# A change to a kernel

A Trainium2 kernel in Tile. Each change is traced through the code before it is run; then its result is given, and at the end why.

## The inputs

From the reference program:

~~~python
D_MODEL = 2048
BATCH = 1
SEQ = 512
DEPTH = 1
POOL_WIDTH = D_MODEL // 2
POOL_WINDOWS = (2, 4, 8, 16)
POOL_GROUPS = len(POOL_WINDOWS)
POOL_GROUP_DIM = POOL_WIDTH // POOL_GROUPS
SB_HEAD_DIM = 128
SB_HEADS = (D_MODEL // 2) // SB_HEAD_DIM
SB_WIDTH = SB_HEADS * SB_HEAD_DIM
N_BRANCHES = 2
IN_WIDTH = POOL_WIDTH + 3 * SB_WIDTH + N_BRANCHES * D_MODEL
D_FF = 4 * D_MODEL
Q_BLOCK = 128
N_MOD = 6
EPS = 1e-6
kernel_name = "hybrid_pool_stickbreak_gated_block"
_drawn_inputs = setup_inputs
def setup_inputs(seed: int = 0) -> dict:
    key = jax.random.key(seed)
    ks = jax.random.split(key, 20)
    f32 = jnp.float32
    L = DEPTH
    def nrm(k, shape, fan_in, gain=1.0):
        return jax.random.normal(k, shape, f32) * (gain * fan_in ** -0.5)
    return {
        "x": jax.random.normal(ks[0], (BATCH, SEQ, D_MODEL), f32),
        "c": jax.random.normal(ks[1], (BATCH, D_MODEL), f32),
        "w_ada": nrm(ks[2], (L, D_MODEL, N_MOD * D_MODEL), D_MODEL, 0.5),
        "b_ada": 0.02 * jax.random.normal(ks[3], (L, N_MOD * D_MODEL), f32),
        "norm1_w": 1.0 + 0.05 * jax.random.normal(ks[4], (L, D_MODEL), f32),
        "w_in": nrm(ks[5], (L, D_MODEL, IN_WIDTH), D_MODEL),
        "q_norm_w": 1.0 + 0.05 * jax.random.normal(ks[6], (L, SB_HEAD_DIM), f32),
        "k_norm_w": 1.0 + 0.05 * jax.random.normal(ks[7], (L, SB_HEAD_DIM), f32),
        "w_pool": nrm(ks[8], (L, POOL_GROUPS, POOL_GROUP_DIM, POOL_GROUP_DIM), POOL_GROUP_DIM),
        "pool_scale": 1.0 + 0.1 * jax.random.normal(ks[9], (L, POOL_WIDTH), f32),
        "w_a_up": nrm(ks[10], (L, POOL_WIDTH, D_MODEL), POOL_WIDTH),
        "w_b_up": nrm(ks[11], (L, SB_WIDTH, D_MODEL), SB_WIDTH),
        "w_o": nrm(ks[12], (L, D_MODEL, D_MODEL), D_MODEL),
        "norm2_w": 1.0 + 0.05 * jax.random.normal(ks[13], (L, D_MODEL), f32),
        "w_ff1": nrm(ks[14], (L, D_MODEL, D_FF), D_MODEL),
        "w_ff2": nrm(ks[15], (L, D_FF, D_MODEL), D_FF),
    }
def setup_inputs(seed=0):
    import zlib
    import numpy as np
    out = dict(_drawn_inputs(seed))
    spreads = {}
    factors = {'norm1_w': 5.35, 'q_norm_w': 8.0, 'k_norm_w': 8.0, 'pool_scale': 3.803, 'norm2_w': 8.0}
    for name, (base, spread) in spreads.items():
        noise = np.random.default_rng([zlib.crc32(name.encode()), seed]).standard_normal(out[name].shape)
        drawn = base * np.exp(spread * noise) if base else spread * noise
        out[name] = __import__('jax').numpy.asarray(drawn.astype(out[name].dtype))
    for name, factor in factors.items():
        out[name] = (out[name] * factor).astype(out[name].dtype)
    return out
~~~

## The kernel

This version passes the check below.

~~~python
import math
from collections import deque
from contextlib import ExitStack
import concourse.bass as bass
import concourse.tile as tile
from concourse import mybir
from concourse.masks import make_identity
from concourse._compat import with_exitstack
F32 = mybir.dt.float32
F32R = mybir.dt.float32r
AF = mybir.ActivationFunctionType
ALU = mybir.AluOpType
PSUM = bass.MemoryType.PSUM
P = 128
T = 512
D = 2048
KT = D // P
NT = T // P
NH = 8
HD = 128
EPS = 1e-6
WINDOWS = (2, 4, 8, 16)
Q0, K0, V0, GA0, GB0 = 1024, 2048, 3072, 4096, 6144
SLOTS = 66
RAW = 4
SPLIT = 5
STAGGER = 9
BLOCKS = (1, 1, 2, 2, 2, 4, 4)
def f(ap):
    return ap.bitcast(F32)
class Item:
    def __init__(self, go, load=None, prep=None, takes=False, frees=False, ticks=0):
        self.go, self.load, self.prep, self.takes, self.frees, self.ticks = go, load, prep, takes, frees, ticks
def spread(main, side, upto=1.0):
    out, n = [], max(1, int(len(main) * upto))
    done = 0
    for i, m in enumerate(main):
        out.append(m)
        want = min(len(side), -(-len(side) * (i + 1) // n))
        out += side[done:want]
        done = want
    return out + side[done:]
def pin_order(tc):
    last = {}
    for ins in list(tc.nc.cur_bb.bb.instructions):
        if type(ins).__name__.startswith("Bass"):
            continue
        if ins.engine in last:
            tc.add_manual_dep(ins, last[ins.engine].name,
                              mybir.DependencyInfo(mybir.DependencyClass.NoSync, mybir.DependencyReason.DATA),
                              reason="program order")
        last[ins.engine] = ins
@with_exitstack
def block_kernel(ctx: ExitStack, tc: tile.TileContext, x, c, w_ada, b_ada, norm1_w, w_in, q_norm_w,
                 k_norm_w, w_pool, pool_scale, w_a_up, w_b_up, w_o, norm2_w, w_ff1, w_ff2, out):
    nc = tc.nc
    x, out = x[0], out[0]
    w_ada, b_ada, w_in, w_pool, w_a_up, w_b_up, w_o, w_ff1, w_ff2 = (
        a[0] for a in (w_ada, b_ada, w_in, w_pool, w_a_up, w_b_up, w_o, w_ff1, w_ff2))
    const = ctx.enter_context(tc.tile_pool(name="const", bufs=1))
    wp = ctx.enter_context(tc.tile_pool(name="wp", bufs=RAW))
    sl = ctx.enter_context(tc.tile_pool(name="sl", bufs=SLOTS))
    acc = ctx.enter_context(tc.tile_pool(name="acc", bufs=4, space=PSUM))
    misc = ctx.enter_context(tc.tile_pool(name="misc", bufs=1, space=PSUM))
    count = [0]
    def name_of(name):
        count[0] += 1
        return f"{name}_{count[0]}"
    def slot(dtype=F32, name="t"):
        return sl.tile([P, T], dtype, tag="slot", name=name_of(name))
    turn = [0]
    def accum():
        turn[0] += 1
        more = phase["banks"]
        if turn[0] % (4 + more) < 4:
            return acc.tile([P, T], F32, tag="acc", name=name_of("ps"))
        return ps_pool().tile([P, T], F32, tag="more", name=name_of("ps"))
    def misc_ps():
        return misc.tile([P, T], F32, tag="misc", name=name_of("pm"))
    def split_into(src, hi, lo, scale=None):
        if scale is None:
            nc.scalar.activation(hi, src, AF.Copy)
            nc.vector.tensor_tensor(lo, src, f(hi), op=ALU.subtract)
        else:
            nc.scalar.activation(hi, src, AF.Copy, scale=scale)
            nc.vector.scalar_tensor_tensor(lo, src, scale, f(hi), op0=ALU.mult, op1=ALU.subtract)
    def split(src, name="s", scale=None):
        hi, lo = slot(F32R, name + "h"), slot(F32R, name + "l")
        split_into(src, hi, lo, scale)
        return hi, lo
    def newton(v, r, t):
        nc.vector.tensor_tensor(t, r, r, op=ALU.mult)
        nc.vector.tensor_tensor(t, t, v, op=ALU.mult)
        nc.vector.tensor_scalar(t, t, -0.5, 1.5, op0=ALU.mult, op1=ALU.add)
        nc.vector.tensor_tensor(r, r, t, op=ALU.mult)
    def rsqrt_table(v, r):
        nc.scalar.activation(r, v, AF.Ln)
        nc.scalar.activation(r, r, AF.Exp, scale=-0.5)
    ident = const.tile([P, P], F32, name="ident")
    make_identity(nc, ident)
    ones = const.tile([P, P], F32, name="ones")
    nc.gpsimd.memset(ones, 1.0)
    ones_r = const.tile([P, P], F32R, name="ones_r")
    nc.vector.tensor_copy(ones_r, ones)
    tri_f = const.tile([P, P], F32, name="tri_f")
    nc.gpsimd.affine_select(out=tri_f, in_=ones, pattern=[[-1, P]], compare_op=ALU.is_gt, fill=0.0,
                            base=0, channel_multiplier=1)
    tri = const.tile([P, P], F32R, name="tri")
    nc.vector.tensor_copy(tri, tri_f)
    rcount = const.tile([P, 16], F32, name="rcount")
    for i in range(16):
        nc.gpsimd.memset(rcount[:, i:i + 1], 1.0 / (i + 1))
    phase = {"sb": None, "ps": None, "banks": 0}
    def open_pools(sb=None, ps=None, banks=0):
        phase["banks"], turn[0] = banks, 0
        for kind, args in (("sb", sb), ("ps", ps)):
            if phase[kind] is not None:
                phase[kind][0].close()
                phase[kind] = None
            if args is not None:
                name, bufs = args
                stack = ExitStack()
                kw = {} if kind == "sb" else {"space": PSUM}
                phase[kind] = (stack, stack.enter_context(tc.tile_pool(name=name, bufs=bufs, **kw)))
    def sb_pool():
        return phase["sb"][1]
    def ps_pool():
        return phase["ps"][1]
    open_pools(("xp", 1), ("st", 3))
    def start_ps():
        return ps_pool().tile([P, T], F32, tag="st", name=name_of("st"))
    va = sb_pool().tile([P, P], F32, name="va")
    vb = sb_pool().tile([P, P], F32, name="vb")
    rows = lambda v: v.rearrange("(a p) -> a p", p=P)
    nc.scalar.dma_start(vb[0:16, :], rows(c[0]))
    nc.scalar.dma_start(vb[16:17, :], q_norm_w)
    nc.scalar.dma_start(vb[17:18, :], k_norm_w)
    nc.scalar.dma_start(vb[18:26, :], rows(pool_scale[0]))
    nc.scalar.dma_start(va[0:96, :], rows(b_ada))
    nc.scalar.dma_start(va[96:112, :], rows(norm1_w[0]))
    nc.scalar.dma_start(va[112:128, :], rows(norm2_w[0]))
    xs = []
    for t in range(NT):
        xs.append(sb_pool().tile([P, D], F32, name=f"x{t}"))
        nc.sync.dma_start(xs[t], x[t * P:(t + 1) * P, :])
    vaT = const.tile([P, P], F32, name="vaT")
    vbT = const.tile([P, 26], F32, name="vbT")
    pv = misc_ps()
    nc.tensor.transpose(pv[:, 0:26], vb[0:26, :], ident[0:26, 0:26])
    nc.vector.tensor_copy(vbT, pv[:, 0:26])
    pv = misc_ps()
    nc.tensor.transpose(pv[:, 0:P], va, ident)
    nc.vector.tensor_copy(vaT, pv[:, 0:P])
    baT, n1T, n2T = vaT[:, 0:96], vaT[:, 96:112], vaT[:, 112:128]
    psT = vbT[:, 18:26]
    sc = const.tile([P, KT], F32, name="sc")
    nc.scalar.activation(sc, vbT[:, 0:16], AF.Sigmoid)
    nc.vector.tensor_tensor(sc, sc, vbT[:, 0:16], op=ALU.mult)
    scz = const.tile([P, KT, 32], F32, name="scz")
    nc.gpsimd.memset(scz, 0.0)
    nc.vector.tensor_copy(scz[:, :, 0:1], sc.rearrange("p (k o) -> p k o", o=1))
    wqk = const.tile([P, 1], F32, name="wqk")
    nc.vector.scalar_tensor_tensor(wqk, vbT[:, 16:17], 1.0 / math.sqrt(HD), vbT[:, 17:18],
                                   op0=ALU.mult, op1=ALU.mult)
    a1, sh1, a2, sh2 = (const.tile([P, KT], F32, name=n) for n in ("a1", "sh1", "a2", "sh2"))
    def rms_rows(ssq, name):
        rv, rr, rt = (const.tile([P, NT], F32, name=name + n) for n in "vrt")
        nc.vector.tensor_reduce(rv, ssq, axis=mybir.AxisListType.X, op=ALU.add)
        nc.vector.tensor_scalar(rv, rv, 1.0 / D, EPS, op0=ALU.mult, op1=ALU.add)
        rsqrt_table(rv, rr)
        newton(rv, rr, rt)
        diag = slot(name="diag")
        for t in range(NT):
            nc.vector.tensor_scalar(diag[:, t * P:(t + 1) * P], ident, rr[:, t:t + 1], None, op0=ALU.mult)
        pr = misc_ps()
        nc.tensor.matmul(pr, lhsT=ones, rhs=diag, start=True, stop=True)
        rb = slot(name="rb")
        nc.vector.tensor_copy(rb, pr)
        return rb
    def raw_tile():
        return wp.tile([P, 2 * T], F32, tag="raw", name=name_of("raw"))
    def load_raw(w, k0, nk, c0, width):
        raw = raw_tile()
        r = w[k0 * P:(k0 + nk) * P, :]
        view = raw[:, 0:nk * width].rearrange("p (a n) -> p a n", n=width)
        runs = (c0,) if isinstance(c0, int) else c0
        n = width // len(runs)
        for i, cc in enumerate(runs):
            nc.sync.dma_start(view[:, :, i * n:(i + 1) * n], r[:, cc:cc + n].rearrange("(a p) n -> p a n", p=P))
        return raw
    def split_tiles():
        return (wp.tile([P, T], F32R, tag="whi", name=name_of("whi"), bufs=SPLIT),
                wp.tile([P, T], F32R, tag="wlo", name=name_of("wlo"), bufs=SPLIT))
    def products(ps, lh, ll, rh, rl, start, stop):
        nc.tensor.matmul(ps, lhsT=lh, rhs=rh, start=start, stop=False)
        nc.tensor.matmul(ps, lhsT=lh, rhs=rl, start=False, stop=False)
        nc.tensor.matmul(ps, lhsT=ll, rhs=rh, start=False, stop=stop)
    def group(w, c0, act, evac, k_lo, k_hi, w_k0=0, token_major=False, ticks=1):
        ps, items = [None] * 4, []
        for k0 in range(k_lo, k_hi, 2):
            nk, cell = min(2, k_hi - k0), {}
            def load(k0=k0, nk=nk, cell=cell):
                cell["raw"] = load_raw(w, w_k0 + k0, nk, c0, T)
            for kk in range(nk):
                def prep(kk=kk, cell=cell):
                    cell[kk] = split_tiles()
                    split_into(cell["raw"][:, kk * T:(kk + 1) * T], *cell[kk])
                def go(k=k0 + kk, kk=kk, cell=cell):
                    wh, wl = cell[kk]
                    ah, al = act[k]
                    for i in range(4):
                        if k == k_lo:
                            ps[i] = accum()
                        cols = slice(i * P, (i + 1) * P)
                        if token_major:
                            products(ps[i], ah[:, cols], al[:, cols], wh, wl, k == k_lo, k == k_hi - 1)
                        else:
                            products(ps[i], wh[:, cols], wl[:, cols], ah, al, k == k_lo, k == k_hi - 1)
                        if k == k_hi - 1:
                            evac(i, ps[i])
                items.append(Item(go, load if kk == 0 else None, prep, kk == 0, kk == nk - 1, ticks))
        return items
    def do(fn, *args):
        return Item(lambda: fn(*args))
    def ada(section, k0, nk, finish, on_pe=False, extra=None):
        width = nk * P
        col0 = section * D + k0 * P
        per = min(KT, 2 * T // width)
        st, items = {}, []
        for c0 in range(0, KT, per):
            cell = {}
            def load(c0=c0, cell=cell):
                cell["raw"] = load_raw(w_ada, c0, per, col0, width)
            def go(c0=c0, cell=cell):
                if not st:
                    st["sum"] = start_ps() if on_pe else slot(name="ada")
                s = st["sum"]
                for kk in range(per):
                    k = c0 + kk
                    raw = cell["raw"][:, kk * width:(kk + 1) * width]
                    if on_pe:
                        j = k % 4
                        nc.tensor.matmul(s[32 * j:32 * (j + 1), 0:width], lhsT=scz[:, k, :], rhs=raw,
                                         start=k < 4, stop=k >= KT - 4, tile_position=(0, 32 * j),
                                         skip_group_check=True)
                    elif k == 0:
                        nc.vector.tensor_scalar(s[:, 0:width], raw, sc[:, 0:1], None, op0=ALU.mult)
                    else:
                        nc.vector.scalar_tensor_tensor(s[:, 0:width], raw, sc[:, k:k + 1], s[:, 0:width],
                                                       op0=ALU.mult, op1=ALU.add)
            if on_pe:
                items.append(Item(go, load, takes=True, frees=True))
            else:
                items.append(Item(None, load, go, takes=True, frees=True))
        def end():
            s = st["sum"]
            if on_pe:
                part = slot(name="ada")
                nc.scalar.activation(part[:, 0:width], s[:, 0:width], AF.Copy)
                s = part
            finish(s)
        items.append(Item(end, extra) if on_pe else Item(None, extra, end))
        return items
    def ada_columns(section, k0, nk, dest, norm=None, on_pe=False):
        def finish(s):
            pr = misc_ps()
            for j in range(nk):
                nc.tensor.matmul(pr[:, j:j + 1], lhsT=s[:, j * P:(j + 1) * P], rhs=ones[:, 0:1],
                                 start=True, stop=True)
            bias = baT[:, section * KT + k0:section * KT + k0 + nk]
            o = dest[:, k0:k0 + nk]
            if norm is None:
                nc.vector.tensor_tensor(o, pr[:, 0:nk], bias, op=ALU.add)
            else:
                nc.vector.scalar_tensor_tensor(o, pr[:, 0:nk], 1.0, bias, op0=ALU.add, op1=ALU.add)
                nc.vector.tensor_tensor(o, o, norm[:, k0:k0 + nk], op=ALU.mult)
        return ada(section, k0, nk, finish, on_pe)
    def ada_rows(section, kb, dest):
        col0, cell = section * D + kb * T, {}
        def load():
            cell["b"] = slot(name="brow")
            nc.sync.dma_start(cell["b"][0:1, :], b_ada[col0:col0 + T].rearrange("(o n) -> o n", o=1))
        def finish(s):
            nc.vector.tensor_tensor(s[0:1, :], s[0:1, :], cell["b"][0:1, :], op=ALU.add)
            sh, sl_ = split(s, "adr")
            pr = misc_ps()
            nc.tensor.matmul(pr, lhsT=ones_r, rhs=sh, start=True, stop=False)
            nc.tensor.matmul(pr, lhsT=ones_r, rhs=sl_, start=False, stop=True)
            dest[kb] = slot(name="gate")
            nc.scalar.activation(dest[kb], pr, AF.Copy)
        return ada(section, 4 * kb, 4, finish, extra=load)
    side, waiting = [], deque()
    clock = {"now": 0, "next": 0}
    def tick():
        clock["now"] += 1
        if waiting and clock["now"] >= clock["next"] and waiting[0][0]():
            _, makers, gap = waiting.popleft()
            side.extend(m() for m in makers)
            clock["next"] = clock["now"] + gap
        for g in list(side):
            try:
                next(g)
            except StopIteration:
                side.remove(g)
    def drain():
        while side or waiting:
            tick()
    def each(fn, args):
        def steps():
            for a in args:
                fn(a)
                yield
        return steps()
    h = [None] * KT
    xT = [slot(name="xT") for _ in range(KT)]
    ssq = const.tile([P, NT, 4], F32, name="ssq")
    for half in range(2):
        ts = (2 * half, 2 * half + 1)
        cols = slice(half * 256, half * 256 + 256)
        for t in ts:
            for j in range(4):
                nc.scalar.activation(slot(name="junk"), xs[t][:, j * T:(j + 1) * T], AF.Square,
                                     accum_out=ssq[:, t, j:j + 1])
        for k in range(0, KT, 2):
            pt = start_ps()
            for kk in range(2):
                for i, t in enumerate(ts):
                    o = kk * 256 + i * P
                    nc.tensor.transpose(pt[:, o:o + P], xs[t][:, (k + kk) * P:(k + kk + 1) * P], ident)
            nc.scalar.activation(xT[k][:, cols], pt[:, 0:256], AF.Copy)
            nc.vector.tensor_copy(xT[k + 1][:, cols], pt[:, 256:512])
    rb1 = rms_rows(ssq, "n1")
    def make_h(k):
        nc.vector.scalar_tensor_tensor(xT[k], xT[k], a1[:, k:k + 1], rb1, op0=ALU.mult, op1=ALU.mult)
        hh, hl = slot(F32R, "hh"), slot(F32R, "hl")
        nc.scalar.activation(hh, xT[k], AF.Identity, bias=sh1[:, k:k + 1])
        nc.vector.scalar_tensor_tensor(hl, xT[k], sh1[:, k:k + 1], f(hh), op0=ALU.add, op1=ALU.subtract)
        h[k] = (hh, hl)
    first = {n: [None] * 4 for n in ("qk0", "v0", "qk1", "v1")}
    plan = ((("qk0"), (Q0, K0), False), ("v0", V0, True), ("qk1", (Q0 + 256, K0 + 256), False),
            ("v1", V0 + 512, True))
    def add_up(tiles, begin):
        def evac(i, ps):
            if begin:
                tiles[i] = slot(name="sum")
                nc.scalar.activation(tiles[i], ps, AF.Copy)
            else:
                nc.vector.tensor_tensor(tiles[i], ps, tiles[i], op=ALU.add)
        return evac
    stream = []
    starts = [sum(BLOCKS[:b]) for b in range(len(BLOCKS))]
    def ada_block(b):
        k0, nk = starts[b], BLOCKS[b]
        return (ada_columns(1, k0, nk, a1, n1T, on_pe=True)
                + ada_columns(0, k0, nk, sh1, on_pe=nk < 4)
                + [do(make_h, k) for k in range(k0, k0 + nk)])
    stream += ada_block(0)
    for b, (k0, nk) in enumerate(zip(starts, BLOCKS)):
        main = []
        for n, cols, tm in plan:
            main += group(w_in, cols, h, add_up(first[n], b == 0), k0, k0 + nk, token_major=tm, ticks=0)
        stream += spread(main, ada_block(b + 1), 0.8) if b + 1 < len(BLOCKS) else main
    OFF = (0, 512, 1024, 896)
    W5 = 1280
    qk = {}
    vraw, vs = {}, {}
    kq = {}
    attn, attn_s = [None] * NH, [None] * NH
    def put(store, key):
        store[key] = [None] * 4
        def evac(i, ps):
            store[key][i] = slot(name="pr")
            nc.scalar.activation(store[key][i], ps, AF.Copy)
        return evac
    def split_v(g):
        vs[g] = [None] * NT
        def one(i):
            vs[g][i] = split(vraw[g][i], "v")
        return each(one, range(NT))
    def keys(p):
        st = kq[p] = {"k": [None, None]}
        kv, rk, kt = (const.tile([P, 8], F32, name=f"{n}{p}") for n in ("kv", "rk", "kt"))
        for i in range(2):
            sq = slot(name="ksq")
            nc.scalar.activation(sq, qk[p][2 + i], AF.Square)
            yield
            pk = misc_ps()
            for s in range(NT):
                nc.tensor.matmul(pk[:, s:s + 1], lhsT=sq[:, s * P:(s + 1) * P], rhs=ones[:, 0:1],
                                 start=True, stop=True)
            st["k"][i] = split(qk[p][2 + i], "k")
            yield
            nc.vector.tensor_scalar(kv[:, 4 * i:4 * i + 4], pk[:, 0:4], 1.0 / HD, EPS, op0=ALU.mult, op1=ALU.add)
        rsqrt_table(kv, rk)
        newton(kv, rk, kt)
        st["rk"] = rk
        yield
    def wide(dtype=F32, name="w"):
        return sb_pool().tile([P, W5], dtype, tag="at", name=name_of(name))
    def zps(name):
        return ps_pool().tile([P, 1536], F32, tag="z", name=name_of(name))
    def before_query(t):
        for s in range(NT):
            d = t[:, OFF[s]:OFF[s] + P]
            nc.gpsimd.affine_select(out=d, in_=d, pattern=[[1, P]], compare_op=ALU.is_gt, fill=0.0,
                                    base=0, channel_multiplier=-1)
    def head(p, i):
        hd = 2 * p + i
        g, hc = hd // 4, (hd % 4) * P
        span = [slice(OFF[s], OFF[s] + T - s * P) for s in range(NT)]
        q = qk[p][i]
        sq = slot(name="sq")
        nc.scalar.activation(sq, q, AF.Square)
        yield
        sqh, sql = split(sq, "sq")
        yield
        pq = misc_ps()
        nc.tensor.matmul(pq, lhsT=ones_r, rhs=sqh, start=True, stop=False)
        nc.tensor.matmul(pq, lhsT=ones_r, rhs=sql, start=False, stop=True)
        yield
        v, r = slot(name="qv"), slot(name="qr")
        nc.vector.tensor_scalar(v, pq, 1.0 / HD, EPS, op0=ALU.mult, op1=ALU.add)
        rsqrt_table(v, r)
        yield
        newton(v, r, sq)
        nc.vector.scalar_tensor_tensor(r, q, wqk, r, op0=ALU.mult, op1=ALU.mult)
        yield
        qh, ql = split(r, "qn")
        yield
        kh, kl = kq[p]["k"][i]
        z = zps("z")
        for s in range(NT):
            ks, ts = slice(s * P, (s + 1) * P), slice(s * P, T)
            products(z[:, span[s]], kh[:, ks], kl[:, ks], qh[:, ts], ql[:, ts], True, True)
        yield
        zs = wide(name="zs")
        for s in range(NT):
            nc.scalar.activation(zs[:, span[s]], z[:, span[s]], AF.Copy,
                                 scale=kq[p]["rk"][:, 4 * i + s:4 * i + s + 1])
        yield
        t1 = wide(name="t1")
        nc.scalar.activation(t1, zs, AF.Abs)
        yield
        nc.scalar.activation(t1, t1, AF.Exp, scale=-1.0)
        yield
        nc.scalar.activation(t1, t1, AF.Ln, bias=1.0)
        yield
        nl = wide(name="nl")
        nc.vector.scalar_tensor_tensor(nl, zs, 0.0, t1, op0=ALU.max, op1=ALU.add)
        nc.vector.scalar_tensor_tensor(zs, zs, 0.0, t1, op0=ALU.min, op1=ALU.subtract)
        before_query(nl)
        yield
        nh, nlo = wide(F32R, "nh"), wide(F32R, "nlo")
        split_into(nl, nh, nlo)
        yield
        suf = zps("suf")
        for s in range(NT):
            o = suf[:, span[s]]
            for j in range(s, NT):
                lhs, oo = tri if j == s else ones_r, o[:, (j - s) * P:]
                nc.tensor.matmul(oo, lhsT=lhs, rhs=nh[:, span[j]], start=j == s, stop=False)
                nc.tensor.matmul(oo, lhsT=lhs, rhs=nlo[:, span[j]], start=False, stop=j == NT - 1)
        yield
        nc.vector.tensor_tensor(zs, zs, suf[:, 0:W5], op=ALU.subtract)
        yield
        nc.scalar.activation(zs, zs, AF.Exp)
        before_query(zs)
        yield
        ah, al = wide(F32R, "ah"), wide(F32R, "al")
        split_into(zs, ah, al)
        yield
        po = misc_ps()
        for s in range(NT):
            vh, vl = vs[g][s]
            products(po[:, s * P:], vh[:, hc:hc + P], vl[:, hc:hc + P], ah[:, span[s]], al[:, span[s]],
                     s == 0, s == NT - 1)
        yield
        attn[hd] = slot(name="attn")
        nc.scalar.activation(attn[hd], po, AF.Copy)
        yield
    def after_start():
        open_pools(("at", 5), ("zps", 1))
        qk[0], qk[1], vraw[0], vraw[1] = (first[n] for n in ("qk0", "qk1", "v0", "v1"))
        for hd in range(NH):
            p, i = hd // 2, hd % 2
            makers = [lambda p=p, i=i: head(p, i)]
            if i == 0:
                makers.insert(0, lambda p=p: keys(p))
            if hd % 4 == 0:
                makers.insert(0, lambda g=hd // 4: split_v(g))
            waiting.append((lambda p=p: p in qk and qk[p][3] is not None, makers, STAGGER))
    stream.append(do(after_start))
    us, pieces = {}, [None] * 8
    yp = [None] * 8
    def pool_steps(g2):
        for i in range(4):
            u, w = us[g2][i], WINDOWS[2 * g2 + i // 2]
            cur, step = u, 1
            while step < w:
                nxt = slot(name="us")
                nc.vector.tensor_copy(nxt[:, 0:step], cur[:, 0:step])
                nc.vector.tensor_tensor(nxt[:, step:], cur[:, step:], cur[:, 0:T - step], op=ALU.add)
                cur, step = nxt, 2 * step
                if step in (4, 16):
                    yield
            pd = slot(name="pd")
            nc.vector.tensor_tensor(pd[:, 0:w - 1], cur[:, 0:w - 1], rcount[:, 0:w - 1], op=ALU.mult)
            nc.vector.tensor_tensor(pd[:, 0:w - 1], pd[:, 0:w - 1], u[:, 0:w - 1], op=ALU.subtract)
            nc.vector.scalar_tensor_tensor(pd[:, w - 1:], cur[:, w - 1:], 1.0 / w, u[:, w - 1:],
                                           op0=ALU.mult, op1=ALU.subtract)
            pieces[4 * g2 + i] = split(pd, "pd")
            yield
    def mix(g):
        cell = {}
        def load():
            cell["raw"] = load_raw(w_pool[g], 0, 2, 0, 256)
        def prep():
            cell["w"] = split_tiles()
            split_into(cell["raw"][:, 0:T], *cell["w"])
        def go():
            wh, wl = cell["w"]
            for e in range(2):
                pm = accum()
                for ci in range(2):
                    cols = slice(ci * 256 + e * P, ci * 256 + (e + 1) * P)
                    products(pm, wh[:, cols], wl[:, cols], *pieces[2 * g + ci], ci == 0, ci == 1)
                yp[2 * g + e] = split(pm, "yp", psT[:, 2 * g + e:2 * g + e + 1])
        return [Item(go, load, prep, True, True)]
    sig = {}
    def put_sig(kind, j):
        def evac(i, ps):
            s = sig[kind, 4 * j + i] = slot(name="sig")
            nc.scalar.activation(s, ps, AF.Sigmoid)
        return evac
    def win(cols, evac):
        return group(w_in, cols, h, evac, 0, KT)
    stream += win((Q0 + 512, K0 + 512), put(qk, 2))
    stream += win((Q0 + 768, K0 + 768), put(qk, 3))
    stream += win(0, put(us, 0))
    stream += win(512, put(us, 1))
    stream += win(GA0, put_sig("a", 0))
    stream.append(do(drain))
    merged, ms = [None] * KT, [None] * KT
    gate1, gate2 = [None] * 4, [None] * 4
    stream.append(do(lambda: open_pools(("mg", 1), ("pb", 3), 3)))
    def merged_tile(n):
        return sb_pool().tile([P, T], F32, name=f"merged_{n}")
    def put_ya(j):
        def evac(i, ps):
            n = 4 * j + i
            s = sig.pop(("a", n))
            if merged[n] is None:
                merged[n] = merged_tile(n)
            nc.vector.tensor_tensor(merged[n], ps, s, op=ALU.mult)
        return evac
    def put_ga(j):
        def evac(i, ps):
            n = 4 * j + i
            merged[n] = sig["a", n] = merged_tile(n)
            nc.scalar.activation(merged[n], ps, AF.Sigmoid)
        return evac
    def put_yb(j):
        def evac(i, ps):
            n = 4 * j + i
            s = sig.pop(("b", n))
            nc.vector.tensor_tensor(s, ps, s, op=ALU.mult)
            nc.vector.tensor_tensor(merged[n], merged[n], s, op=ALU.add)
        return evac
    def split_attn(i):
        attn_s[i] = split(attn[i], "at")
    def split_merged(n):
        ms[n] = split(merged[n], "ms")
    stream.append(do(lambda: side.append(pool_steps(0))))
    stream += win(GA0 + T, put_ga(1))
    stream.append(do(drain))
    stream += mix(0) + mix(1)
    stream.append(do(lambda: side.append(pool_steps(1))))
    stream += win(GA0 + 2 * T, put_ga(2))
    stream.append(do(drain))
    stream += mix(2) + mix(3)
    main = []
    main += win(GA0 + 3 * T, put_ga(3))
    for j in range(4):
        main += group(w_a_up, T * j, yp, put_ya(j), 0, 8)
    side_ada = []
    for kb in range(2):
        side_ada += ada_columns(4, 4 * kb, 4, a2, n2T)
        side_ada += ada_columns(3, 4 * kb, 4, sh2)
    stream += spread(main, side_ada)
    main = [do(lambda: side.append(each(split_attn, range(NH))))]
    for j in range(4):
        main += win(GB0 + T * j, put_sig("b", j))
        if j == 3:
            main.append(do(lambda: side.append(each(split_merged, range(12)))))
        main += group(w_b_up, T * j, attn_s, put_yb(j), 0, 8, ticks=2)
    side_ada = []
    for kb in range(4):
        side_ada += ada_rows(2, kb, gate1)
    for kb in range(2, 4):
        side_ada += ada_columns(4, 4 * kb, 4, a2, n2T)
        side_ada += ada_columns(3, 4 * kb, 4, sh2)
    stream += spread(main, side_ada, 0.9)
    stream.append(do(drain))
    stream += [do(split_merged, n) for n in range(12, 16)]
    x2 = [[None] * 4 for _ in range(NT)]
    x2T, h2 = [None] * KT, [None] * KT
    ssq2 = const.tile([P, NT, 4], F32, name="ssq2")
    def load_x2(j):
        def load():
            for t in range(NT):
                x2[t][j] = slot(name="x2")
                nc.sync.dma_start(x2[t][j], x[t * P:(t + 1) * P, T * j:T * (j + 1)])
        return Item(lambda: None, load)
    def put_o(j):
        def evac(t, ps):
            tmp = slot(name="wo")
            nc.vector.tensor_tensor(tmp, ps, gate1[j], op=ALU.mult)
            nc.vector.tensor_tensor(x2[t][j], x2[t][j], tmp, op=ALU.add)
            nc.scalar.activation(tmp, x2[t][j], AF.Square, accum_out=ssq2[:, t, j:j + 1])
        return evac
    def transpose_x2(k):
        pt = ps_pool().tile([P, T], F32, tag="pt", name=name_of("pt"))
        for t in range(NT):
            nc.tensor.transpose(pt[:, t * P:(t + 1) * P], x2[t][k // 4][:, k % 4 * P:(k % 4 + 1) * P], ident)
        x2T[k] = slot(name="x2T")
        nc.scalar.activation(x2T[k], pt, AF.Copy, scale=a2[:, k:k + 1])
    stream.append(do(lambda: open_pools(None, ("pt2", 3))))
    main = []
    for j in range(4):
        items = [load_x2(j)] + group(w_o, T * j, ms, put_o(j), 0, KT, token_major=True, ticks=0)
        if j:
            items[4:4] = [do(transpose_x2, k) for k in range(4 * j - 4, 4 * j)]
        main += items
    side_ada = []
    for kb in range(4):
        side_ada += ada_rows(5, kb, gate2)
    stream += spread(main, side_ada, 0.9)
    stream += [do(transpose_x2, k) for k in range(12, 16)]
    def second_norm():
        rb = rms_rows(ssq2, "n2")
        for k in range(KT):
            nc.vector.tensor_tensor(x2T[k], x2T[k], rb, op=ALU.mult)
            hh, hl = slot(F32R, "h2h"), slot(F32R, "h2l")
            nc.scalar.activation(hh, x2T[k], AF.Identity, bias=sh2[:, k:k + 1])
            nc.vector.scalar_tensor_tensor(hl, x2T[k], sh2[:, k:k + 1], f(hh), op0=ALU.add, op1=ALU.subtract)
            h2[k] = (hh, hl)
    stream.append(do(second_norm))
    HC = 8
    CHUNKS = 4 * KT // HC
    stream.append(do(lambda: open_pools(("hp", 2 * HC), ("pc", 3), 3)))
    def put_hidden(hid, j):
        def evac(i, ps):
            r = slot(name="relu")
            nc.scalar.activation(r, ps, AF.Relu)
            nc.vector.tensor_tensor(r, r, r, op=ALU.mult)
            hh, hl = (sb_pool().tile([P, T], F32R, tag="hid", name=name_of("hid")) for _ in range(2))
            split_into(r, hh, hl)
            hid[4 * j + i] = (hh, hl)
        return evac
    def put_out(ch, j):
        def evac(t, ps):
            tmp = slot(name="ff")
            nc.vector.tensor_tensor(tmp, ps, gate2[j], op=ALU.mult)
            nc.vector.tensor_tensor(x2[t][j], x2[t][j], tmp, op=ALU.add)
            if ch == CHUNKS - 1:
                nc.scalar.dma_start(out[t * P:(t + 1) * P, T * j:T * (j + 1)], x2[t][j])
        return evac
    for ch in range(CHUNKS):
        hid = [None] * HC
        for j in range(HC // 4):
            stream += group(w_ff1, (ch * HC + 4 * j) * P, h2, put_hidden(hid, j), 0, KT, ticks=0)
        for j in range(4):
            stream += group(w_ff2, T * j, hid, put_out(ch, j), 0, HC, ch * HC, token_major=True, ticks=0)
    loaded = taken = prepped = ahead = 0
    def load_next():
        nonlocal loaded, taken
        s = stream[loaded]
        if s.load:
            s.load()
            taken += s.takes
        loaded += 1
    def prep_next():
        nonlocal prepped, ahead, taken
        s = stream[prepped]
        if s.prep:
            s.prep()
            ahead += s.go is not None
            taken -= s.frees
        prepped += 1
    for i, it in enumerate(stream):
        while loaded <= i:
            load_next()
        while prepped <= i:
            prep_next()
        while loaded < len(stream) and (not stream[loaded].takes or taken < RAW):
            load_next()
        if it.go:
            it.go()
            ahead -= it.prep is not None
        if not it.prep:
            taken -= it.frees
        while prepped < loaded and ahead < SPLIT - 1:
            prep_next()
        for _ in range(it.ticks):
            tick()
    open_pools()
    pin_order(tc)
_INS = ["x", "c", "w_ada", "b_ada", "norm1_w", "w_in", "q_norm_w", "k_norm_w", "w_pool", "pool_scale",
        "w_a_up", "w_b_up", "w_o", "norm2_w", "w_ff1", "w_ff2"]
_OUTS = [((1, T, D), "float32")]
def kernel(**inputs):
    import numpy as _np
    import concourse.bacc as _bacc
    import concourse.tile as _tile
    from concourse import mybir as _mybir
    from concourse.bass_utils import run_bass_kernel_spmd as _run
    nc = _bacc.Bacc("TRN2", target_bir_lowering=False, num_devices=1)
    arrays, args = {}, []
    for name in _INS:
        a = _np.ascontiguousarray(inputs[name])
        arrays[f"in_{name}_dram"] = a
        args.append(nc.dram_tensor(f"in_{name}_dram", a.shape, _mybir.dt.from_np(a.dtype), kind="ExternalInput").ap())
    for i, (shape, dtype) in enumerate(_OUTS):
        dt = _mybir.dt.from_np(_np.dtype(dtype))
        args.append(nc.dram_tensor(f"out_{i}_dram", shape, dt, kind="ExternalOutput").ap())
    with _tile.TileContext(nc) as tc:
        block_kernel(tc, *args)
    r = _run(nc, [arrays], core_ids=[0])
    got = tuple(r.results[0][f"out_{i}_dram"] for i in range(len(_OUTS)))
    return got[0]
~~~

## The check

Each version is built for the chip and then run in the instruction-level simulator with its race detector on. The run must end, and the outputs must be finite and agree with the reference within bounds. A version can fail by a data race, a semaphore race, a deadlock, NaN or inf, wrong values, a read of memory that it has not written, or a refusal by the build. The simulator fills memory that was never written with NaN and refuses most reads of bytes that still belong to an earlier tile. Tile gives a tile its slot at its first write; tiles of one tag take their slots in the order in which the code first writes them, while other ready work may be reordered; a deadlock over slots is found when the kernel is built.

## Change 1, to the kernel above

~~~diff
--- before.py
+++ after.py
@@ -29,7 +29,7 @@
 def f(ap):
     return ap.bitcast(F32)
 class Item:
-    def __init__(self, go, load=None, prep=None, takes=False, frees=False, ticks=0):
+    def __init__(self, go, load=None, prep=None, takes=None, frees=None, ticks=0):
         self.go, self.load, self.prep, self.takes, self.frees, self.ticks = go, load, prep, takes, frees, ticks
 def spread(main, side, upto=1.0):
     out, n = [], max(1, int(len(main) * upto))
@@ -153,8 +153,10 @@
     nc.vector.tensor_copy(vaT, pv[:, 0:P])
     baT, n1T, n2T = vaT[:, 0:96], vaT[:, 96:112], vaT[:, 112:128]
     psT = vbT[:, 18:26]
+    log_exp = lambda: nc.scalar.preload_act_table_set("natural_log_exp_and_others")
     sc = const.tile([P, KT], F32, name="sc")
     nc.scalar.activation(sc, vbT[:, 0:16], AF.Sigmoid)
+    log_exp()
     nc.vector.tensor_tensor(sc, sc, vbT[:, 0:16], op=ALU.mult)
     scz = const.tile([P, KT, 32], F32, name="scz")
     nc.gpsimd.memset(scz, 0.0)
@@ -177,17 +179,18 @@
         rb = slot(name="rb")
         nc.vector.tensor_copy(rb, pr)
         return rb
-    def raw_tile():
-        return wp.tile([P, 2 * T], F32, tag="raw", name=name_of("raw"))
-    def load_raw(w, k0, nk, c0, width):
-        raw = raw_tile()
+    raw_free = {"wp": RAW, "rx": 0}
+    def load_raw(cell, w, k0, nk, c0, width):
+        cell["pool"] = "wp" if raw_free["wp"] > 0 else "rx"
+        raw_free[cell["pool"]] -= 1
+        pool = wp if cell["pool"] == "wp" else sb_pool()
+        raw = cell["raw"] = pool.tile([P, 2 * T], F32, tag="raw", name=name_of("raw"))
         r = w[k0 * P:(k0 + nk) * P, :]
         view = raw[:, 0:nk * width].rearrange("p (a n) -> p a n", n=width)
         runs = (c0,) if isinstance(c0, int) else c0
         n = width // len(runs)
         for i, cc in enumerate(runs):
             nc.sync.dma_start(view[:, :, i * n:(i + 1) * n], r[:, cc:cc + n].rearrange("(a p) n -> p a n", p=P))
-        return raw
     def split_tiles():
         return (wp.tile([P, T], F32R, tag="whi", name=name_of("whi"), bufs=SPLIT),
                 wp.tile([P, T], F32R, tag="wlo", name=name_of("wlo"), bufs=SPLIT))
@@ -200,7 +203,7 @@
         for k0 in range(k_lo, k_hi, 2):
             nk, cell = min(2, k_hi - k0), {}
             def load(k0=k0, nk=nk, cell=cell):
-                cell["raw"] = load_raw(w, w_k0 + k0, nk, c0, T)
+                load_raw(cell, w, w_k0 + k0, nk, c0, T)
             for kk in range(nk):
                 def prep(kk=kk, cell=cell):
                     cell[kk] = split_tiles()
@@ -218,7 +221,8 @@
                             products(ps[i], wh[:, cols], wl[:, cols], ah, al, k == k_lo, k == k_hi - 1)
                         if k == k_hi - 1:
                             evac(i, ps[i])
-                items.append(Item(go, load if kk == 0 else None, prep, kk == 0, kk == nk - 1, ticks))
+                items.append(Item(go, load if kk == 0 else None, prep,
+                                  cell if kk == 0 else None, cell if kk == nk - 1 else None, ticks))
         return items
     def do(fn, *args):
         return Item(lambda: fn(*args))
@@ -230,7 +234,7 @@
         for c0 in range(0, KT, per):
             cell = {}
             def load(c0=c0, cell=cell):
-                cell["raw"] = load_raw(w_ada, c0, per, col0, width)
+                load_raw(cell, w_ada, c0, per, col0, width)
             def go(c0=c0, cell=cell):
                 if not st:
                     st["sum"] = start_ps() if on_pe else slot(name="ada")
@@ -249,9 +253,9 @@
                         nc.vector.scalar_tensor_tensor(s[:, 0:width], raw, sc[:, k:k + 1], s[:, 0:width],
                                                        op0=ALU.mult, op1=ALU.add)
             if on_pe:
-                items.append(Item(go, load, takes=True, frees=True))
+                items.append(Item(go, load, takes=cell, frees=cell))
             else:
-                items.append(Item(None, load, go, takes=True, frees=True))
+                items.append(Item(None, load, go, takes=cell, frees=cell))
         def end():
             s = st["sum"]
             if on_pe:
@@ -347,6 +351,8 @@
             else:
                 nc.vector.tensor_tensor(tiles[i], ps, tiles[i], op=ALU.add)
         return evac
+    open_pools(("rx", 8), ("st", 3))
+    raw_free["rx"] = 8
     stream = []
     starts = [sum(BLOCKS[:b]) for b in range(len(BLOCKS))]
     def ada_block(b):
@@ -489,7 +495,7 @@
             if hd % 4 == 0:
                 makers.insert(0, lambda g=hd // 4: split_v(g))
             waiting.append((lambda p=p: p in qk and qk[p][3] is not None, makers, STAGGER))
-    stream.append(do(after_start))
+    stream.append(Item(after_start, lambda: raw_free.update(rx=-99)))
     us, pieces = {}, [None] * 8
     yp = [None] * 8
     def pool_steps(g2):
@@ -513,7 +519,7 @@
     def mix(g):
         cell = {}
         def load():
-            cell["raw"] = load_raw(w_pool[g], 0, 2, 0, 256)
+            load_raw(cell, w_pool[g], 0, 2, 0, 256)
         def prep():
             cell["w"] = split_tiles()
             split_into(cell["raw"][:, 0:T], *cell["w"])
@@ -525,7 +531,7 @@
                     cols = slice(ci * 256 + e * P, ci * 256 + (e + 1) * P)
                     products(pm, wh[:, cols], wl[:, cols], *pieces[2 * g + ci], ci == 0, ci == 1)
                 yp[2 * g + e] = split(pm, "yp", psT[:, 2 * g + e:2 * g + e + 1])
-        return [Item(go, load, prep, True, True)]
+        return [Item(go, load, prep, cell, cell)]
     sig = {}
     def put_sig(kind, j):
         def evac(i, ps):
@@ -624,7 +630,7 @@
             nc.tensor.transpose(pt[:, t * P:(t + 1) * P], x2[t][k // 4][:, k % 4 * P:(k % 4 + 1) * P], ident)
         x2T[k] = slot(name="x2T")
         nc.scalar.activation(x2T[k], pt, AF.Copy, scale=a2[:, k:k + 1])
-    stream.append(do(lambda: open_pools(None, ("pt2", 3))))
+    stream += [do(log_exp), do(lambda: open_pools(None, ("pt2", 3)))]
     main = []
     for j in range(4):
         items = [load_x2(j)] + group(w_o, T * j, ms, put_o(j), 0, KT, token_major=True, ticks=0)
@@ -635,16 +641,15 @@
     for kb in range(4):
         side_ada += ada_rows(5, kb, gate2)
     stream += spread(main, side_ada, 0.9)
+    rb2 = {}
+    def make_h2(k):
+        nc.vector.tensor_tensor(x2T[k], x2T[k], rb2["rb"], op=ALU.mult)
+        hh, hl = slot(F32R, "h2h"), slot(F32R, "h2l")
+        nc.scalar.activation(hh, x2T[k], AF.Identity, bias=sh2[:, k:k + 1])
+        nc.vector.scalar_tensor_tensor(hl, x2T[k], sh2[:, k:k + 1], f(hh), op0=ALU.add, op1=ALU.subtract)
+        h2[k] = (hh, hl)
+    stream.append(do(lambda: rb2.update(rb=rms_rows(ssq2, "n2"))))
     stream += [do(transpose_x2, k) for k in range(12, 16)]
-    def second_norm():
-        rb = rms_rows(ssq2, "n2")
-        for k in range(KT):
-            nc.vector.tensor_tensor(x2T[k], x2T[k], rb, op=ALU.mult)
-            hh, hl = slot(F32R, "h2h"), slot(F32R, "h2l")
-            nc.scalar.activation(hh, x2T[k], AF.Identity, bias=sh2[:, k:k + 1])
-            nc.vector.scalar_tensor_tensor(hl, x2T[k], sh2[:, k:k + 1], f(hh), op0=ALU.add, op1=ALU.subtract)
-            h2[k] = (hh, hl)
-    stream.append(do(second_norm))
     HC = 8
     CHUNKS = 4 * KT // HC
     stream.append(do(lambda: open_pools(("hp", 2 * HC), ("pc", 3), 3)))
@@ -668,37 +673,42 @@
     for ch in range(CHUNKS):
         hid = [None] * HC
         for j in range(HC // 4):
-            stream += group(w_ff1, (ch * HC + 4 * j) * P, h2, put_hidden(hid, j), 0, KT, ticks=0)
+            main = group(w_ff1, (ch * HC + 4 * j) * P, h2, put_hidden(hid, j), 0, KT, ticks=0)
+            if ch == j == 0:
+                main = [it for k in range(KT) for it in (do(make_h2, k), main[k])]
+            stream += main
         for j in range(4):
             stream += group(w_ff2, T * j, hid, put_out(ch, j), 0, HC, ch * HC, token_major=True, ticks=0)
-    loaded = taken = prepped = ahead = 0
+    loaded = prepped = ahead = 0
     def load_next():
-        nonlocal loaded, taken
+        nonlocal loaded
         s = stream[loaded]
         if s.load:
             s.load()
-            taken += s.takes
         loaded += 1
+    def free(cell):
+        if cell is not None:
+            raw_free[cell["pool"]] += 1
     def prep_next():
-        nonlocal prepped, ahead, taken
+        nonlocal prepped, ahead
         s = stream[prepped]
         if s.prep:
             s.prep()
             ahead += s.go is not None
-            taken -= s.frees
+            free(s.frees)
         prepped += 1
     for i, it in enumerate(stream):
         while loaded <= i:
             load_next()
         while prepped <= i:
             prep_next()
-        while loaded < len(stream) and (not stream[loaded].takes or taken < RAW):
+        while loaded < len(stream) and (stream[loaded].takes is None or max(raw_free.values()) > 0):
             load_next()
         if it.go:
             it.go()
             ahead -= it.prep is not None
         if not it.prep:
-            taken -= it.frees
+            free(it.frees)
         while prepped < loaded and ahead < SPLIT - 1:
             prep_next()
         for _ in range(it.ticks):
~~~

### Trace

1. The hunks, in order.
- `Item`: `takes`/`frees` now hold a cell dict or None.
- `log_exp`: a new ScalarE table preload, after the Sigmoid and before the second-norm phase.
- `load_raw`: fills `cell["raw"]` and picks pool `wp` (4 slots) or `sb_pool()` (8 slots, tag "raw"), with counts in `raw_free`.
- `group`, `ada`, `mix`: pass cells.
- Before `stream`: `open_pools(("rx", 8), ("st", 3))` replaces xp/st.
- `after_start`: gains a load step that sets rx to -99.
- `second_norm`: split into an `rms_rows` item (before transposes 12 to 15) and 16 `make_h2` items interleaved with the first w_ff1 group.
- Driver: `taken` becomes `raw_free`.

2. SBUF space of rx. Old xp holds `va`, `vb` (512 B each) and four x tiles of 8192 B, which is 33792 B per partition. rx holds 8 x 4096 = 32768 B. `open_pools` closes the old sb pool before it enters the new one, so the phase peak does not grow. PSUM is acc 4 + misc 1 + st 3 = 8 banks, as before, because the old st is closed first.

3. Does anything still read xp or the old st after the close? `xs` is read by the Square activations and by the transposes in the `half` loop, and `va`/`vb` only by the two early transposes. The `pt` tiles are read by two copies in that loop. `rms_rows(ssq, "n1")` uses const, slot and misc. All of these precede the new `open_pools`. The rx DMAs are emitted later, in the driver, and Tile tracks the reuse of the region. Nothing later names those tiles.

4. Pool choice on the first trips. Start: wp=4, rx=8. At i=0 the forced load takes wp to 3. The run-ahead loop continues while `max(raw_free.values()) > 0`: three more loads go to wp, then eight to rx, and it stops at a taking item with both at 0. Twelve live tiles sit in twelve slots. An ada `go` on PE runs, then `if not it.prep: free(it.frees)` returns one to the pool recorded in its own cell. The next load takes that pool.

5. Can a tile be freed in the count before its last access is in the code? A group cell is returned by the prep of its last kk, and both preps read raw; preps run in stream order, so kk=0 has already been emitted. PE ada cells are returned after `go`. Non-PE ada cells have `go` as prep and are returned after it. `mix` returns after its prep. Each count returns only after the last read in program order, so a new DMA waits only on earlier instructions. Tile allocates slots from a free pool, and the pinned order then has no backward edge.

6. Could the forced `while loaded <= i` load meet wp=0 and choose rx illegally? It happens only when loaded == i, so every earlier cell-bearing item has been prepped or run. When the run-ahead loop tests item i + 1, at most a half-used group cell and the current PE ada cell are still counted, fewer than RAW=4, so `loaded` passes i + 1 and only i=0 forces a load. All wp tiles are then free and wp=4.

7. The end of rx. Suspicion: is a tile placed in rx after rx closes, or read after it closes? The load of the `after_start` item runs `raw_free.update(rx=-99)`, and loads run in stream order, so every tile of a later item is chosen with rx negative. At most eight outstanding rx cells return, giving -91, so `max` is then wp alone. While rx is above 0 the current sb pool is rx, because `after_start`'s `go` comes after its load. Before that `go`, `while prepped <= i` has prepped all earlier items and all earlier `go`s have run. So all rx readers precede the close, and the at pool follows.

8. Do longer load leads disturb other tags? Loads that write slots are `brow` and `x2`; both lie far after `after_start`, when wp alone limits the lead to four again. In the first phase the loads touch only raw.

9. Split tiles: SPLIT=5 for whi and wlo, `ahead < SPLIT - 1`. The ahead bookkeeping is unchanged, since the edit in `prep_next` replaces only the `taken` line. More loaded items let prep run further past ada items, still at most four with a `go`, plus the current one.

10. Preload. `nc.scalar.preload_act_table_set(...)` has no SBUF or PSUM operand. Its builder is left out, so its acceptance cannot be derived from the printed lines. The name is a real set: the Trainium skill's ScalarE activation page lists `natural_log_exp_and_others` as holding both exp and ln, with cheap functions as filler in every set. Could the preload leave Sigmoid with a wrong table? The first call follows the first Sigmoid; later Sigmoids (`put_sig`, `put_ga`) need another set. That page states that a back-end pass puts a load before each activation that needs one, so a switch costs time only. The second call follows the last `put_sig` and `drain`; after it come Copy, Square, Ln, Exp, Identity and Relu.

11. `rms_rows(ssq2, "n2")` moved ahead of transposes 12 to 15. Who writes ssq2? `put_o(j)` writes `ssq2[:, t, j:j + 1]` for t=0..3, j=0..3; the last are in the final item of the w_o group, k=15. `spread` emits all of main and all of side before the next stream item. All 16 columns exist. The four transposes then write x2T[12..15] from pt2, still open, because the hp/pc open item comes after.

12. Interleave. The first group has 16 items, one per k, as nk=2 yields two each. The list is make_h2(0), main[0], ... make_h2(15), main[15]. `go` reads `act[k]` at run time, and `h2[k]` is set one item before. Preps that run ahead read only weights. `do(make_h2, k)` binds k as an argument. `rb2["rb"]` is filled by the earlier item. Later groups see all of h2.

13. Slots of the 66: x2 16, gate2 4, rb 1, x2T 16-k, h2 2k. At k=15 with its own pair that is 16+4+1+1+32=54. The first evac comes in main[15], after make_h2(15), when x2T and rb are dead, and adds relu slots to 52. Before that, rb and diag (2) join x2 16, x2T 12 and gate2 4. It fits.

14. PSUM in the interleave: four accumulators open at k=0 and stay open through k=15; make_h2 uses no PSUM. The VectorE and ScalarE ops of make_h2 between the PE items wait on rb, x2T and sh2, all earlier; the w_ff1 preps there wait on raw loads and on split tiles that earlier matmuls free. sh2 columns 0 to 15 were complete by the end of the attention-merge phase. No cycle.

15. Reusing the pool name "st" in a second `tile_pool` is the remaining builder question; tile names stay unique through `name_of`, and the printed lines show no conflict.

16. Weighing. No data, slot or order fault was found. The riskiest new access is a raw tile in rx around `after_start`; `raw_free.update(rx=-99)` in the in-order load step closes it. What remains is builder acceptance of the preload and of the repeated pool name, neither contradicted by a printed line. The forecast is a pass.

Verdict before the run: it passes the check (chance of passing: 83 in 100).

### Result

The version passed the check.

## Why change 1 passed

A near version deadlocked:

~~~text
DeadlockException: Deadlock detected!
Tile raw_70_368 (needed by I-369, InstDMACopy from kernel.py::191) is waiting for a slot of tag 'raw' of pool 'rx' (bufs=8); all of that tag's slots are held by raw_59_344, raw_60_346, raw_62_350, raw_63_352, raw_66_359, raw_67_362, raw_68_364, raw_69_366.
If the tiles on a line above must be live at the same time, raise bufs= for their tag or give some of them another tag.
  line 732, in kernel: with _tile.TileContext(nc) as tc:
~~~

From that version to this one (the hunks that bear on the fault; 5 others are left out):

~~~diff
--- before.py
+++ after.py
@@ -699,5 +703,5 @@
         while prepped <= i:
             prep_next()
-        while loaded < len(stream) and (not stream[loaded].takes or max(raw_free.values()) > 0):
+        while loaded < len(stream) and (stream[loaded].takes is None or max(raw_free.values()) > 0):
             load_next()
         if it.go:
~~~

The easiest place to break is the load gate. Each `cell` is `{}` until its `load_raw` writes `cell["pool"]` and `cell["raw"]`, and the gate tests an item before its load. In Python `{}` is falsy. `stream[loaded].takes is None` still sees a taking item, so `max(raw_free.values()) > 0` limits loads to 4 + 8 tiles.

The near version tested `not stream[loaded].takes`: true for every unloaded item, so the first pass of the driver issued every load before the first `go`. After four `wp` tiles all others went to `rx`. The message agrees: `raw_70_368` waits on `rx`, eight slots held. By count the first raw tile is raw_54, so raw_58 to raw_69 are twelve `rx` tiles; raw_58, 61, 64 and 65, absent from the list, are the first block's four group tiles, already split.

Likely loop, not named by the message: slots of one tag are first written in code order. The early `brow` and `x2` loads put `slot` writes before the first `part` copy, yet queue behind raw_70 on `nc.sync`. PE waits for `part` and never reads raw_59. The rule comes from the code (truthiness) and the message. A test `if cell:` in `free` would be harmless: a cell is filled when freed.

On a chip. No chip run of this version is shown, and a pass in the simulator leaves that open.

The trace in hindsight. Step 4 decided it: 3 + 8 further loads after the first, stopping with both counts at 0. That is right, but it never asked whether an empty `cell` counts as taking, so the condition protecting the stop went untested. Step 8's "the loads touch only raw" likewise depends on that gate. Step 16 credits `raw_free.update(rx=-99)`, which guards the pool's end, a different risk.

Recounted: 33792 and 32768 B, 8 banks, -91, 54 and 52 slots all hold. Steps 10 and 15 rested on builder code left out; the pass settles that the build takes the preload and the repeated pool name, for build and simulator only.

To carry over. When a flag becomes a dict that is filled later, check every truth test made before the fill: `{}` is falsy, so a limit on loads ahead can vanish while the lines that keep the counters still look right.
